# A change to a kernel

A Trainium2 kernel in raw Bass. Each change is traced through the code before it is run; then its result is given, and at the end why.

## The inputs

From the reference program:

~~~python
D_MODEL = 1024
BATCH = 1
SEQ = 512
DEPTH = 2
ATTN_HEADS = 8
HEAD_DIM = 64
ATTN_WIDTH = ATTN_HEADS * HEAD_DIM
DILATED_PATTERNS = ((128, 1), (512, 4), (2048, 16))
REL_BUCKETS = 32
REL_MAX_DISTANCE = 1024
SSD_HEADS = 16
SSD_HEADDIM = 64
SSD_INNER = SSD_HEADS * SSD_HEADDIM
SSD_GROUPS = 2
SSD_STATE = 128
SSD_XBC = SSD_INNER + 2 * SSD_GROUPS * SSD_STATE
SSD_CONV = 7
SSD_CHUNK = 128
SC_WIDTH = 512
SC_CONV = 3
MIX_WIDTH = ATTN_WIDTH + SSD_INNER + SC_WIDTH
N_IN = 3 * ATTN_WIDTH + SSD_INNER + SSD_XBC + 2 * SSD_HEADS + 3 * SC_WIDTH
D_FF = 2816
FFN_CONV = 3
EPS = 1e-6
NEG_INF = -1e30
kernel_name = "hybrid_dilated_ssd_shortconv_encoder"
_drawn_inputs = setup_inputs
def setup_inputs(seed: int = 0) -> dict:
    key = jax.random.key(seed)
    ks = jax.random.split(key, 24)
    nrm = lambda k, shape: jax.random.normal(k, shape, jnp.float32)
    dt0 = jnp.exp(jax.random.uniform(ks[8], (DEPTH, 2, SSD_HEADS), jnp.float32,
                                     math.log(1e-3), math.log(1e-1)))
    return {
        "x": nrm(ks[0], (BATCH, SEQ, D_MODEL)),
        "rel_table": 0.5 * nrm(ks[1], (REL_BUCKETS, ATTN_HEADS)),
        "norm1_g": 1.0 + 0.1 * nrm(ks[2], (DEPTH, D_MODEL)),
        "w_in": nrm(ks[3], (DEPTH, D_MODEL, N_IN)) * D_MODEL ** -0.5,
        "q_norm_g": 1.0 + 0.1 * nrm(ks[4], (DEPTH, HEAD_DIM)),
        "k_norm_g": 1.0 + 0.1 * nrm(ks[5], (DEPTH, HEAD_DIM)),
        "ssd_conv_w": nrm(ks[6], (DEPTH, SSD_CONV, SSD_XBC)) * SSD_CONV ** -0.5,
        "ssd_conv_b": 0.01 * nrm(ks[7], (DEPTH, SSD_XBC)),
        "ssd_dt_bias": dt0 + jnp.log(-jnp.expm1(-dt0)),
        "ssd_a_log": jnp.log(jax.random.uniform(ks[9], (DEPTH, 2, SSD_HEADS), jnp.float32, 1.0, 16.0)),
        "ssd_d": 1.0 + 0.1 * nrm(ks[10], (DEPTH, SSD_HEADS)),
        "ssd_norm_g": 1.0 + 0.1 * nrm(ks[11], (DEPTH, SSD_INNER)),
        "sc_conv_w": nrm(ks[12], (DEPTH, SC_CONV, SC_WIDTH)) * SC_CONV ** -0.5,
        "sc_conv_b": 0.01 * nrm(ks[13], (DEPTH, SC_WIDTH)),
        "w_out": nrm(ks[14], (DEPTH, MIX_WIDTH, D_MODEL)) * MIX_WIDTH ** -0.5,
        "norm2_g": 1.0 + 0.1 * nrm(ks[15], (DEPTH, D_MODEL)),
        "ffn_w_up": nrm(ks[16], (DEPTH, D_MODEL, 2 * D_FF)) * D_MODEL ** -0.5,
        "ffn_conv_w": nrm(ks[17], (DEPTH, FFN_CONV, 2 * D_FF)) * FFN_CONV ** -0.5,
        "ffn_conv_b": 0.01 * nrm(ks[18], (DEPTH, 2 * D_FF)),
        "ffn_w_down": nrm(ks[19], (DEPTH, D_FF, D_MODEL)) * D_FF ** -0.5,
    }
def setup_inputs(seed=0):
    import zlib
    import numpy as np
    out = dict(_drawn_inputs(seed))
    spreads = {}
    factors = {'q_norm_g': 6.744,
     'k_norm_g': 5.996,
     'ssd_conv_b': 3.958,
     'sc_conv_b': 8.0,
     'ffn_conv_b': 6.478}
    for name, (base, spread) in spreads.items():
        noise = np.random.default_rng([zlib.crc32(name.encode()), seed]).standard_normal(out[name].shape)
        drawn = base * np.exp(spread * noise) if base else spread * noise
        out[name] = __import__('jax').numpy.asarray(drawn.astype(out[name].dtype))
    for name, factor in factors.items():
        out[name] = (out[name] * factor).astype(out[name].dtype)
    return out
~~~

## The kernel

This version passes the check below. Parts that the changes do not touch are left out, as marked.

~~~python
import math
from contextlib import ExitStack
import numpy as np
import concourse.bass as bass
from concourse import mybir
F32, F32R = mybir.dt.float32, mybir.dt.float32r
ACT, ALU = mybir.ActivationFunctionType, mybir.AluOpType
P = 128
D_MODEL, SEQ, DEPTH = 1024, 512, 2
HEADS, HEAD_DIM = 8, 64
PATTERNS = ((128, 1), (512, 4), (2048, 16))
BUCKETS, MAX_DISTANCE = 32, 1024
SSD_HEADS, SSD_GROUPS = 16, 2
SSD_TAPS, D_FF = 7, 2816
EPS, NEG = 1e-6, -1e30
ATTN_W, SSD_W, SC_W = 512, 1024, 512
KT = D_MODEL // P
QT = SEQ // P
CHUNK = KT * P
FF_T = D_FF // P
DOWN_C = -(-FF_T // KT)
DIR = 32
# ... lines 23 to 25 left out
C_DT, C_OUT = 44, 46
# ... lines 27 to 39 left out
PA_N1, PA_N2, PA_QG, PA_KG = _cols(KT), _cols(KT), _cols(1), _cols(1)
PA_CONV7, PA_D, PA_SNG = _cols(12 * 8), _cols(8), _cols(8)
PA_SC, PA_FF = _cols(4 * 4), _cols(2 * FF_T * 4)
PA_DTB, PA_ALOG = _cols(64), _cols(64)
PA_N = _at
# ... lines 45 to 50 stand in the diff
    def __call__(self, ins):
        ins.then_inc(self.sem, 1)
        self.n += 1
        self.eng.wait_ge(self.sem, self.value())
    def value(self):
        return self.n if self.turn is None else self.turn[0] * self.turn[1] + self.n
# ... lines 57 to 62 left out
def build_trunk(nc, a):
# ... lines 64 to 66 left out
    def sem(name):
        return ctx.enter_context(nc.semaphore(name))
# ... lines 69 to 79 left out
    X = sb("x_stream", [P, KT, SEQ])
    CON = sb("constants", [P, len(CONSTS), P])
    con = {n: CON[:, i, :] for i, n in enumerate(CONSTS)}
# ... lines 83 to 87 left out
    WLO = sb("w_lo", [P, 2, CHUNK], F32R)
    T = sb("t_normed", [P, 2, SEQ])
    SQ = sb("squares", [P, 2, SEQ])
    RSTD = sb("rstd", [P, SEQ])
    DT = sb("dt", [P, QT, 64])
    DA = sb("dt_a", [P, QT, 64])
    SM = sb("small", [P, 4, QT * 64])
    EW = sb("decays", [P, QT, P])
    WS = sb("state_weights", [P, QT, 64])
    AS = sb("cumsum_columns", [P, QT, 64])
# ... lines 98 to 108 left out
    PTS, BIAS = o1["probs_t"], o1["bias_t"]
    XT, BT, CSHI, CSLO, EA = (o1[n] for n in ("x_tok", "b_tok", "cs_hi", "cs_lo", "exp_cs"))
    o2 = overlay(
        "region_m",
        [("ff_hi", [P, FF_T, SEQ], F32R), ("ff_lo", [P, FF_T, SEQ], F32R), ("ff_gate", [P, 2, SEQ], F32),
         ("ff_val", [P, 2, SEQ], F32), ("ff_silu", [P, SEQ], F32), ("ff_prod", [P, SEQ], F32)],
        [("mh_ssd", [P, 8, SEQ], F32R), ("ml_ssd", [P, 8, SEQ], F32R), ("mh_at", [P, 4, SEQ], F32R),
         ("ml_at", [P, 4, SEQ], F32R), ("mh_sc", [P, 4, SEQ], F32R), ("ml_sc", [P, 4, SEQ], F32R)],
        [("z", [P, 8, SEQ], F32), ("xc", [P, 8, SEQ], F32), ("q", [P, 4, SEQ], F32), ("k", [P, 4, SEQ], F32),
         ("qk_sq", [P, 8, SEQ], F32), ("bc", [P, 4, SEQ], F32), ("v", [P, QT, ATTN_W], F32),
# ... lines 119 to 125 stand in the diff
    )
# ... lines 127 to 137 stand in the diff
    scratch = nc.dram_tensor("bias_rows", [HEADS, P, REL], F32).ap()
    layer_go = sem("layer_go")
    x_stored = sem("x_stored")
    con_landed, x_landed, setup_landed = sem("con_landed"), sem("x_landed"), sem("setup_landed")
    idr_done, eps_done = sem("idr_done"), sem("eps_done")
    bias_mm, bias_row, bias_stored = sem("bias_mm"), sem("bias_row"), sem("bias_stored")
    first_cleared = layer_end = sem("layer_end")
    par_landed = sem("par_landed")
    w_landed = [sem("w_landed0"), sem("w_landed1")]
    w_hi, w_lo = sem("w_hi"), sem("w_lo")
    w_used = sem("w_used")
    evac = [sem("evac0"), sem("evac1")]
    dve_step = sem("dve_step")
    sq_done, ss_done, ln_done, root_done = sem("sq_done"), sem("ss_done"), sem("ln_done"), sem("root_done")
    t_done = sem("t_done")
    n_hi, n_lo = sem("n_hi"), sem("n_lo")
    x_added = sem("x_added")
    tap_first, silu_done = sem("tap_first"), sem("silu_done")
    qk_sq, qk_ss, qk_ln, qk_root, qk_norm = (sem(n) for n in ("qk_sq", "qk_ss", "qk_ln", "qk_root", "qk_norm"))
    v_copied = sem("v_copied")
    cx_tap, sc_hi, sc_lo = sem("cx_tap"), sem("sc_hi_done"), sem("sc_lo_done")
# ... lines 159 to 171 stand in the diff
        return PAR[:, col:col + n] if isinstance(col, int) else PAR[:, bass.ds(col, n)]
    def tile_of(tensor, t):
        if isinstance(t, int):
            return tensor[:, t, :]
        return tensor[:, bass.ds(t, 1), :].rearrange("p a s -> p (a s)")
    def column(d, h):
        return d * DIR + h
    def direction_chunk(j):
        d, i = j % 2, j // 2
        return d, (i if d == 0 else QT - 1 - i)
    def rms_hi(name, k):
        if name in ("norm1", "norm2"):
# ... lines 184 to 190 stand in the diff
        sp.dma_start(CON[:, :, :], a["constants"]).then_inc(con_landed, 16)
        sp.dma_start(X[:, :, :], a["x_t"].rearrange("(k p) s -> p k s", p=P)).then_inc(x_landed, 16)
        sp.dma_start(o2["onehot"][:, :], a["onehot"]).then_inc(setup_landed, 16)
        sp.dma_start(o2["log_count"][:, :], a["log_count"]).then_inc(setup_landed, 16)
        sp.dma_start(o2["table"][:, :], a["rel_table"]).then_inc(setup_landed, 16)
        sp.wait_ge(bias_row, 2)
        sp.dma_start(scratch, o2["bias_row"][:, :].unsqueeze(1).to_broadcast([HEADS, P, REL])).then_inc(bias_stored, 16)
        def load(src, row, b, chunk, n=CHUNK, first=False):
            if not first:
                sp.wait_ge(w_lo, chunk - 1)
# ... lines 201 to 242 left out
    def _(pool):
        g = nc.gpsimd
        def w_low(b, done):
            pool.wait_ge(w_hi, done)
            g.tensor_tensor(WLO[:, b, :], W[:, b, :], WHI[:, b, :].bitcast(F32), ALU.subtract).then_inc(w_lo, 1)
        def low_next(first, count):
            with pool.Fori(0, count // 2) as i:
                for b in range(2):
                    w_low(b, i * 2 + (first + b + 3))
        def rms_low(name, dst):
            for k in range(RMS_TILES[name]):
                at = RMS_BASE[name] + k
                pool.wait_ge(n_hi, at + 1)
                g.tensor_tensor(dst(k), T[:, at % 2, :], rms_hi(name, k).bitcast(F32), ALU.subtract).then_inc(n_lo, 1)
        with pool.Fori(0, DEPTH) as layer:
# ... lines 258 to 260 left out
            pool.sem_inc(ff_lo, 1)
# ... lines 262 to 265 left out
            with pool.Fori(0, 2) as i:
                for j in range(6):
                    w_low(j % 2, i * 6 + (C_SC + j + 3))
                    if j % 3 == 2:
                        t = i * 2 + j // 3
                        pool.wait_ge(sc_hi, t + 2)
                        g.tensor_tensor(tile_of(o2["ml_sc"], t), SCP[:, :], tile_of(o2["mh_sc"], t).bitcast(F32),
                                        ALU.subtract).then_inc(sc_lo, 1)
# ... lines 274 to 279 stand in the diff
                    n, col = grp * 6 + j, column(d, 8 * grp)
                    pool.wait_ge(ws_done, 1)
                    pool.wait_ge(tok_copied, 8)
                    if n >= 2:
                        pool.wait_ge(st_mm, n - 1)
                    g.tensor_tensor(XS[:, j % 2, :].rearrange("p (h e) -> p h e", e=64),
# ... lines 286 to 303 stand in the diff
                    w_low(j % 2, i * 4 + (C_UP + j + 3))
                    if j % 2 == 1:
                        t = i * 2 + j // 2
                        pool.wait_ge(ff_hi, t + 2)
                        g.tensor_tensor(tile_of(FLO, t), FP[:, :], tile_of(FHI, t).bitcast(F32), ALU.subtract)\
                            .then_inc(ff_lo, 1)
            low_next(C_DOWN, DOWN_C * KT - 2)
            pool.drain().then_inc(layer_end, 1)
    @block.scalar
    def _(act):
        sc = nc.scalar
        def w_high(b, landed):
            act.wait_ge(w_landed[b], landed)
            sc.activation(WHI[:, b, :], W[:, b, :], ACT.Copy).then_inc(w_hi, 1)
# ... lines 318 to 337 stand in the diff
        act.wait_ge(eps_done, 2)
        act.wait_ge(x_landed, 16)
        with act.Fori(0, DEPTH) as layer:
            act.wait_ge(layer_go, layer + 1)
# ... lines 342 to 348 stand in the diff
                    act.wait_ge(silu_done, acc_read)
                col = tile * 8 + PA_CONV7
                sc.activation(ACC7[:, b, :], bank(b), ACT.Identity, bias=par(col + 7), scale=par(col + 3)).then_inc(tap_first, 1)
            def silu(b, dst, done):
                act.wait_ge(evac[b], done)
                sc.activation(dst, ACC7[:, b, :], ACT.Silu).then_inc(silu_done, 1)
# ... lines 355 to 389 left out
            with act.Fori(0, 2) as i:
                for j in range(6):
                    t = i * 2 + j // 3
                    high_next(C_SC + j, i, 6)
                    if j % 3 == 0:
                        act.wait_ge(evac[j % 2], i * 3 + (N_SC + j - 2) // 2 + 1)
                        sc.activation(SCC[:, :], bank(j % 2), ACT.Copy).then_inc(evac[j % 2], 1)
                    if j % 3 == 1:
                        act.wait_ge(evac[j % 2], i * 3 + ((N_SC + j) // 2 + 1))
                        act.wait_ge(sc_hi, t + 1)
                        sc.activation(SCA[:, :], CX[:, :], ACT.Identity, bias=par(t * 4 + (PA_SC + 3)),
                                      scale=par(t * 4 + (PA_SC + 1))).then_inc(cx_tap, 1)
            for b in range(2):
                high_next(C_DT + b)
            act.wait_ge(dt_x, 1)
            sc.activation(SM[:, 1, :], SM[:, 1, :], ACT.Exp).then_inc(dt_e, 1)
# ... lines 406 to 411 stand in the diff
                if h >= 2:
                    act.wait_ge(at_pv, h - 1)
                sc.activation(PTS[:, h % 2, :, qt * P:qt * P + P], bank(4 + u % 2).rearrange("p (j i) -> p j i", i=P),
                              ACT.Copy).then_inc(at_ptc, 1)
            def at_out(t):
                act.wait_ge(at_pv, 2 * t + 2)
                sc.activation(o2["mh_at"][:, t, :], bank(6 + t % 2), ACT.Copy).then_inc(at_hi, 1)
# ... lines 419 to 429 left out
            at_out(HEADS // 2 - 1)
            act.wait_ge(cs_mm, 1)
            sc.activation(T[0:64, 0, :], BANK[0:64, 2, :], ACT.Copy).then_inc(cs_row, 1)
# ... lines 433 to 440 stand in the diff
                    dst, src = XT[:, n // 2, (n % 2) * 512:(n % 2) * 512 + 512], bank(5 + n % 2)
# ... lines 442 to 464 stand in the diff
                    high_next(C_UP + j, i, 4)
                    sc.activation((FG, FV)[j % 2][:, pb, :], bank(j % 2), ACT.Identity, bias=par(col + 3), scale=par(col + 1))\
                        .then_inc(ff_tap, 1)
                    if j % 2 == 1:
                        act.wait_ge(evac[0], t + (N_UP // 2 + 1))
                        act.wait_ge(ff_hi, t + 1)
                        sc.activation(FS[:, :], FG[:, pb, :], ACT.Silu).then_inc(ff_silu, 1)
# ... lines 472 to 476 left out
    def _(dve):
# ... lines 478 to 487 left out
        with dve.Fori(0, DEPTH) as layer:
# ... lines 489 to 493 left out
            step = Steps(dve, dve_step)
            def rms(name, src, gain):
                base = RMS_BASE[name]
                dve.wait_ge(root_done, list(RMS_BASE).index(name) + 1)
                for k in range(RMS_TILES[name]):
                    if base + k >= 2:
                        dve.wait_ge(n_lo, base + k - 1)
                    v.scalar_tensor_tensor(T[:, k % 2, :], src(k), par(gain + k), RSTD[:, :], ALU.mult, ALU.mult)\
                        .then_inc(t_done, 1)
            def taps(acc, src, col, offsets, last=None):
                for m, (tap, o) in enumerate(offsets):
                    lo, hi = max(0, -o), SEQ - max(0, o)
                    ins = v.scalar_tensor_tensor(acc[:, lo:hi], src[:, lo + o:hi + o], par(col + tap), acc[:, lo:hi],
# ... lines 507 to 519 left out
            for n in range(8):
                dve.wait_ge(evac[n % 2], (N_QK + n) // 2 + 1)
                src = tile_of((Q, K)[n // 4], n % 4)
                v.tensor_tensor(QKSQ[:, n, :], src, src, ALU.mult).then_inc(qk_sq, 1)
            for n in range(8):
                dve.wait_ge(qk_root, 1)
                src = tile_of((Q, K)[n // 4], n % 4)
# ... lines 527 to 545 left out
            dve.wait_ge(w_used, C_OUT)
            for c in range(QT):
                step(v.tensor_tensor(SM[:, 0, 64 * c:64 * c + 64], BANK[:, 2 + c, 0:64], par(PA_DTB, 64), ALU.add))
            dtf = DT[:, :, :].rearrange("p c n -> p (c n)")
# ... lines 550 to 552 left out
            v.tensor_tensor(SM[:, 1, :], SM[:, 1, :], dtf, ALU.subtract).then_inc(dt_x, 1)
            dve.wait_ge(dt_e, 1)
            v.tensor_scalar(SM[:, 2, :], SM[:, 1, :], 1.0, None, ALU.add).then_inc(dt_w, 1)
            dve.wait_ge(dt_w, 1)
            step(v.tensor_scalar(SM[:, 0, :], SM[:, 2, :], 1.0, None, ALU.subtract))
            step(v.tensor_scalar(daf, SM[:, 0, :], 0.0, None, ALU.is_equal))
            step(v.tensor_tensor(SM[:, 0, :], SM[:, 0, :], daf, ALU.add))
            step(v.reciprocal(SM[:, 0, :], SM[:, 0, :]))
            dve.wait_ge(dt_ln, 1)
            step(v.tensor_tensor(SM[:, 3, :], SM[:, 3, :], daf, ALU.add))
# ... lines 563 to 568 stand in the diff
            def at_neg_max(u):
                h, qt = u // 4, u % 4
                dve.wait_ge(at_qk, u + 1)
# ... lines 572 to 574 left out
                at = SEQ - P - P * qt
                v.tensor_tensor_reduce(S[:, u % 2, :], bank(2 + u % 2), BIAS[:, h % 2, at:at + SEQ], scale=-1.0, scalar=3e38,
                                       op0=ALU.add, op1=ALU.min, accum_out=NEGMAX[:, u % 4:u % 4 + 1]).then_inc(at_neg, 1)
            def at_normalize(u):
                dve.wait_ge(at_exp, u + 1)
                col = slice(u % 4, u % 4 + 1)
                step(v.reciprocal(RDEN[:, col], DEN[:, col]))
                v.tensor_scalar(PR[:, u % 2, :], PR[:, u % 2, :], RDEN[:, col], None, ALU.mult).then_inc(at_p, 1)
# ... lines 583 to 592 left out
                    at_low(u // 8 - 1)
            at_low(HEADS // 2 - 1)
            dve.wait_ge(cs_hi, 1)
# ... lines 596 to 631 stand in the diff
                    v.tensor_tensor(chunks(CB[:, d, :]), chunks(bank(6)),
                                    con[("le", "ge")[d]].unsqueeze(1).to_broadcast([P, QT, P]), ALU.mult).then_inc(cb_done, 1)
                dve.wait_ge(cb_done, 2 * grp + 2)
                for j in range(6):
                    (d, c), i, n = direction_chunk(j), j // 2, 6 * grp + j
                    if i == 0:
                        dve.wait_ge(st_mm, n + 1)
# ... lines 639 to 645 stand in the diff
                                         SIN[:, d, i - 1, :].rearrange("p (h e) -> p h e", e=64),
                                         EW[:, c, col:col + 8].unsqueeze(2).to_broadcast([P, 8, 64]), ALU.mult))
                    dve.wait_ge(st_mm, n + 1)
                    v.tensor_tensor(SIN[:, d, i, :], bank(j % 2), T[:, d, :], ALU.add).then_inc(sin_done, 1)
                h0 = 8 * grp
                seg(h0)
                for hh in range(8):
                    if hh < 7:
                        seg(h0 + hh + 1)
                    weigh(h0 + hh)
# ... lines 656 to 665 stand in the diff
                for j in range(4):
                    b, pb, t = j % 2, j // 2, i * 2 + j // 2
                    dve.wait_ge(ff_tap, i * 4 + (j + 1))
                    taps((FG, FV)[b][:, pb, :], bank(b), i * 16 + (PA_FF + 4 * j), [(0, -1), (2, 1)], last=evac[b])
                    if b == 1:
                        dve.wait_ge(evac[b], t + (N_UP // 2 + 1))
                        dve.wait_ge(ff_silu, t + 1)
                        dve.wait_ge(ff_lo, t + 1)
# ... lines 674 to 676 left out
            with dve.Fori(0, KT // 2) as i:
                for b in range(2):
                    dve.wait_ge(w_used, i * (2 * DOWN_C) + (C_DOWN + DOWN_C * (b + 1)))
                    v.tensor_tensor(tile_of(X, i * 2 + b), bank(b), tile_of(X, i * 2 + b), ALU.add).then_inc(evac[b], 1)
            dve.drain().then_inc(layer_end, 1)
    @block.tensor
    def _(pe):
        mm, transpose = nc.tensor.matmul, nc.tensor.transpose
# ... lines 685 to 690 left out
        def products(out, blocks, start, stop):
            for k, (whi, wlo, hhi, hlo) in enumerate(blocks):
                for p, (l, r) in enumerate(((whi, hhi), (whi, hlo), (wlo, hhi))):
                    ins = mm(out, l, r, start=start and k == 0 and p == 0, stop=stop and k == len(blocks) - 1 and p == 2)
            return ins
        def chunk_blocks(b, hs, n=KT):
            at = [slice(P * k, P * k + P) for k in range(n)]
            return [(WHI[:, b, at[k]], WLO[:, b, at[k]], *hs(k)) for k in range(n)]
        def normed(k):
            return HHI[:, k, :], HLO[:, k, :]
        def tiles(c0, n0, count):
            with pe.Fori(0, count // 2) as i:
                for b in range(2):
                    pe.wait_ge(w_lo, i * 2 + (c0 + b + 1))
# ... lines 705 to 721 stand in the diff
                products(bank(b), chunk_blocks(b, normed), True, True).then_inc(w_used, 1)
            tiles(2, 2, C_QK - 2)
            tiles(C_QK, N_QK, 8)
            for j in range(4):
                pe.wait_ge(w_lo, C_V + j + 1)
                for c in range(QT):
                    at = slice(P * c, P * c + P)
                    blocks = [(HHI[:, 2 * j + k, at], HLO[:, 2 * j + k, at], WHI[:, j % 2, 512 * k:512 * k + 512],
                               WLO[:, j % 2, 512 * k:512 * k + 512]) for k in range(2)]
                    ins = products(bank(2 + c), blocks, j == 0, j == 3)
                ins.then_inc(w_used, 1)
            for n in range(8):
# ... lines 734 to 736 left out
                mm(bank(6 + n % 2), con["headones"], QKSQ[:, n, :], start=True, stop=True).then_inc(qk_ss, 1)
# ... lines 738 to 740 left out
            for j in range(2):
                pe.wait_ge(w_lo, C_DT + j + 1)
                for c in range(QT):
                    at = slice(P * c, P * c + P)
                    blocks = [(HHI[:, 4 * j + k, at], HLO[:, 4 * j + k, at], WHI[:, j, 64 * k:64 * k + 64],
                               WLO[:, j, 64 * k:64 * k + 64]) for k in range(4)]
                    ins = products(BANK[:, 2 + c, 0:64], blocks, j == 0, j == 1)
# ... lines 748 to 755 left out
            def turn(u):
# ... lines 757 to 759 left out
                for j in range(QT):
                    ins = transpose(BANK[:, 4 + u % 2, P * j:P * j + P], PR[:, u % 2, P * j:P * j + P], con["ident"])
                ins.then_inc(at_tr, 1)
            def pv(h):
                t, half = h // 2, 64 * (h % 2)
# ... lines 765 to 767 left out
                for j in range(QT):
                    ins = mm(BANK[half:half + 64, 6 + t % 2, :], V[:, j, 64 * h:64 * h + 64], PTS[:, h % 2, j, :],
# ... lines 770 to 784 left out
            for c in range(QT):
                for d in range(2):
                    ins = mm(BANK[DIR * d:DIR * d + DIR, 2, P * c:P * c + P], DA[:, c, DIR * d:DIR * d + DIR],
                             con[("le", "ge")[d]], start=True, stop=True)
            ins.then_inc(cs_mm, 1)
            for c in range(QT):
# ... lines 791 to 793 left out
                ins = mm(BANK[:, 4, P * c + 64:P * c + P], con["ones"], DA[:, c, :], start=True, stop=True)
            ins.then_inc(dec_mm, 1)
            pe.wait_ge(cs_row, 1)
            for c in range(QT):
                ins = transpose(BANK[:, 3, 64 * c:64 * c + 64], T[0:64, 0, P * c:P * c + P], con["ident"][0:64, 0:64])
            ins.then_inc(cs_tr, 1)
            for n in range(10):
                if n >= 2:
                    pe.wait_ge(tok_copied, n - 1)
                for m in range(4):
                    if n < 8:
                        src = XC[:, 4 * (n % 2) + m, P * (n // 2):P * (n // 2) + P]
                    else:
                        c = 2 * (n - 8) + m // 2
                        src = BC[:, m % 2, P * c:P * c + P]
                    ins = transpose(BANK[:, 5 + n % 2, P * m:P * m + P], src, con["ident"])
# ... lines 810 to 833 stand in the diff
                        ins = mm(BANK[:, d, P * c:P * c + P], SIN[:, d, i, at], BC[:, 2 + grp, P * c:P * c + P],
                                 start=True, stop=True)
                ins.then_inc(yo_mm, 1)
            pe.wait_ge(cs_lo, 1)
            pe.wait_ge(cs_col, 1)
            pe.wait_ge(dec_exp, 1)
# ... lines 840 to 852 stand in the diff
                    pe.wait_ge(xs_done, n + 1)
                    if j >= 2:
                        pe.wait_ge(sin_done, n - 1)
                    mm(bank(j % 2), BT[:, c, P * grp:P * grp + P], XS[:, j % 2, :], start=True, stop=True).then_inc(st_mm, 1)
# ... lines 857 to 888 stand in the diff
                        products(bank(b), chunk_blocks(s, lambda k: (FHI[:, KT * j + k, :], FLO[:, KT * j + k, :]), n),
                                 j == 0, j == DOWN_C - 1).then_inc(w_used, 1)
            pe.drain().then_inc(layer_end, 1)
    ctx.close()
def _blocks(w, n_blocks):
    layers, rows, cols = w.shape
    k = rows // P
    chunks = -(-k // n_blocks)
    b = w.reshape(layers, k, P, cols // P, P).transpose(0, 3, 2, 1, 4)
    if chunks * n_blocks != k:
        b = np.concatenate([b, np.zeros(b.shape[:3] + (chunks * n_blocks - k, P), b.dtype)], axis=3)
    b = b.reshape(layers, cols // P, P, chunks, n_blocks * P).transpose(0, 1, 3, 2, 4)
    return np.ascontiguousarray(b.reshape(layers, cols // P * chunks, P, n_blocks * P))
# ... lines 902 to 917 left out
    return np.ascontiguousarray(np.stack([made[n] for n in CONSTS], axis=1).astype(np.float32))
def kernel(x, rel_table, norm1_g, w_in, q_norm_g, k_norm_g, ssd_conv_w, ssd_conv_b, ssd_dt_bias, ssd_a_log, ssd_d,
# ... lines 920 to 927 left out
    sc = np.stack([_blocks(m, KT) for m in (wc, wxin, wb)], axis=2).reshape(DEPTH, 12, P, CHUNK)
# ... lines 929 to 935 left out
    def columns(m):
# ... lines 937 to 942 left out
    conv_ff = np.stack(np.split(conv_ff, 2, axis=2), axis=3)
    params = np.concatenate([p.reshape(DEPTH, P, -1) for p in (
        columns(f(norm1_g)[:, None]), columns(f(norm2_g)[:, None]),
        np.concatenate([f(q_norm_g)] * 2, axis=1)[:, :, None], np.concatenate([f(k_norm_g)] * 2, axis=1)[:, :, None],
        conv7, columns(np.repeat(f(ssd_d), SSD_W // SSD_HEADS, axis=1)[:, None]), columns(f(ssd_norm_g)[:, None]),
        conv_sc, conv_ff,
# ... lines 949 to 960 stand in the diff
    arrays = {n: np.ascontiguousarray(m) for n, m in arrays.items()}
    nc = bacc.Bacc("TRN2", target_bir_lowering=False, num_devices=1)
    aps = {n: nc.dram_tensor(n, m.shape, mybir.dt.from_np(m.dtype), kind="ExternalInput").ap() for n, m in arrays.items()}
    aps["out_t"] = nc.dram_tensor("out_t", (D_MODEL, SEQ), F32, kind="ExternalOutput").ap()
# ... lines 965 to 967 left out
~~~

## The check

Each version is built for the chip and then run in the instruction-level simulator with its race detector on. The run must end, and the outputs must be finite and agree with the reference within bounds. A version can fail by a data race, a semaphore race, a deadlock, NaN or inf, wrong values, a read of memory that it has not written, or a refusal by the build. The simulator fills memory that was never written with NaN and refuses most reads of bytes that still belong to an earlier tile.

## Change 1, to the kernel above

~~~diff
--- before.py
+++ after.py
@@ -45,6 +45,9 @@
 CONSTS = ("ident", "ones", "le", "ge", "gt", "lt", "headones")
 RMS_BASE = {"norm1": 0, "ssd0": 8, "ssd1": 12, "norm2": 16}
 RMS_TILES = {"norm1": KT, "ssd0": 4, "ssd1": 4, "norm2": KT}
+OUT_ORDER = [(m, j) for j in range(2) for m in range(6)] + [(m, j) for m in (6, 7) for j in range(2)]
+def x_ready(k):
+    return OUT_ORDER.index((k, 1)) + 1
 class Steps:
     def __init__(self, eng, sem):
         self.eng, self.sem, self.n, self.turn = eng, sem, 0, None
@@ -119,7 +122,7 @@
          ("conv_acc", [P, 2, SEQ], F32), ("sc_c", [P, SEQ], F32), ("sc_cx", [P, SEQ], F32),
          ("sc_acc", [P, SEQ], F32), ("sc_prod", [P, SEQ], F32)],
         [("pad_a", [P, 36, SEQ], F32), ("cb", [P, 2, SEQ], F32), ("s_in", [P, 2, 3, SEQ], F32),
-         ("x_scaled", [P, 2, SEQ], F32), ("e", [P, 2, 2, SEQ], F32)],
+         ("x_scaled", [P, 2, SEQ], F32), ("e", [P, 2, 2, SEQ], F32), ("g", [P, 2, SEQ], F32)],
         [("pad_b", [P, 40, SEQ], F32), ("scores", [P, 2, SEQ], F32), ("probs", [P, 2, SEQ], F32)],
         [("pad_c", [P, 42, SEQ], F32), ("onehot", [BUCKETS, REL], F32), ("log_count", [HEADS, REL], F32), ("table", [BUCKETS, HEADS], F32),
          ("bias_row", [HEADS, REL], F32)],
@@ -127,11 +130,11 @@
     FHI, FLO, FG, FV, FS, FP = (o2[n] for n in ("ff_hi", "ff_lo", "ff_gate", "ff_val", "ff_silu", "ff_prod"))
     Z, XC, Q, K, QKSQ, BC, V = (o2[n] for n in ("z", "xc", "q", "k", "qk_sq", "bc", "v"))
     ACC7, SCC, CX, SCA, SCP = (o2[n] for n in ("conv_acc", "sc_c", "sc_cx", "sc_acc", "sc_prod"))
-    CB, SIN, XS, E = (o2[n] for n in ("cb", "s_in", "x_scaled", "e"))
+    CB, SIN, XS, E, G = (o2[n] for n in ("cb", "s_in", "x_scaled", "e", "g"))
     S, PR = o2["scores"], o2["probs"]
     def mixed(part, k):
-        where = "at" if k < 4 else "ssd" if k < 12 else "sc"
-        return o2[f"m{part}_{where}"][:, k - (0 if k < 4 else 4 if k < 12 else 12), :]
+        where = "at" if k < 4 else "sc" if k < 8 else "ssd"
+        return o2[f"m{part}_{where}"][:, k - (0 if k < 4 else 4 if k < 8 else 8), :]
     BANK = ctx.enter_context(nc.psum_tensor("banks", [P, 8, SEQ], F32))
     def bank(i):
         return BANK[:, i, :]
@@ -159,13 +162,15 @@
     bias_landed = [sem("bias_landed0"), sem("bias_landed1")]
     at_qk, at_neg, at_exp, at_p = sem("at_qk"), sem("at_neg"), sem("at_exp"), sem("at_p")
     at_tr, at_ptc, at_pv, at_hi, at_lo = sem("at_tr"), sem("at_ptc"), sem("at_pv"), sem("at_hi"), sem("at_lo")
-    dt_x, dt_e, dt_w, dt_ln, a_exp, da_done = (sem(n) for n in ("dt_x", "dt_e", "dt_w", "dt_ln", "a_exp", "da_done"))
+    dt_x, dt_e, dt_w, dt_ln, a_exp, dt_done, lndt_done, da_done = (
+        sem(n) for n in ("dt_x", "dt_e", "dt_w", "dt_ln", "a_exp", "dt_done", "lndt_done", "da_done"))
     cs_mm, cs_row, cs_hi, cs_lo, cs_tr, cs_col = (sem(n) for n in ("cs_mm", "cs_row", "cs_hi_done", "cs_lo_done", "cs_tr", "cs_col"))
     dec_mm, dec_exp, ws_done = sem("dec_mm"), sem("dec_exp"), sem("ws_done")
     tok_tr, tok_copied = sem("tok_tr"), sem("tok_copied")
     cb_mm, cb_done, xs_done, st_mm, sin_done = (sem(n) for n in ("cb_mm", "cb_done", "xs_done", "st_mm", "sin_done"))
-    ab_mm, seg_done, clamp_done, e_done, ea_done = (sem(n) for n in ("ab_mm", "seg_done", "clamp_done", "e_done", "ea_done"))
-    g_done, gs_done, y_mm, yo_mm, y_comb = (sem(n) for n in ("g_done", "gs_done", "y_mm", "yo_mm", "y_comb"))
+    ab_mm, seg_done, e_done, ea_done = (sem(n) for n in ("ab_mm", "seg_done", "e_done", "ea_done"))
+    g_done, gs_done, y_mm, yo_mm, y_read, t_read, y_comb = (
+        sem(n) for n in ("g_done", "gs_done", "y_mm", "yo_mm", "y_read", "t_read", "y_comb"))
     ff_tap, ff_silu, ff_hi, ff_lo = (sem(n) for n in ("ff_tap", "ff_silu_done", "ff_hi_done", "ff_lo_done"))
     last_cleared = ff_lo
     def par(col, n=1):
@@ -184,7 +189,7 @@
             return HHI[:, k, :]
         return o2["mh_ssd"][:, 4 * int(name[-1]) + k, :]
     def rms_bank(name):
-        return bank(6 if name[0] == "n" else 0)
+        return bank(7 if name == "ssd1" else 6)
     block = ctx.enter_context(nc.Block())
     @block.sync
     def _(sp):
@@ -274,6 +279,11 @@
             for b in range(2):
                 w_low(b, C_DT + b + 3)
             pool.wait_ge(sc_lo, 5)
+            def output(t):
+                pool.wait_ge(y_read, t + 1)
+                g.tensor_tensor(XC[:, t, 0:SEQ - P], XC[:, t, 0:SEQ - P], T[:, 1, 0:SEQ - P], ALU.add).then_inc(t_read, 1)
+                pool.wait_ge(t_read, t + 1)
+                g.tensor_tensor(Z[:, t, :], Z[:, t, :], XC[:, t, :], ALU.mult).then_inc(y_comb, 1)
             for grp in range(SSD_GROUPS):
                 for j in range(6):
                     d, c = direction_chunk(j)
@@ -286,18 +296,20 @@
                                     XT[:, c, 512 * grp:512 * grp + 512].rearrange("p (h e) -> p h e", e=64),
                                     WS[:, c, col:col + 8].unsqueeze(2).to_broadcast([P, 8, 64]), ALU.mult)\
                         .then_inc(xs_done, 1)
-                for hh in range(8 + 1):
+                for hh in range(8):
                     h = 8 * grp + hh
-                    if hh < 8:
-                        for d in range(2):
-                            pool.wait_ge(seg_done, 2 * h + d + 1)
-                            g.tensor_scalar(E[:, d, h % 2, :], E[:, d, h % 2, :], 0.0, None, ALU.min).then_inc(clamp_done, 1)
-                    if hh >= 1:
-                        pool.wait_ge(g_done, h)
-                        g.tensor_tensor(E[:, 0, (h - 1) % 2, :], E[:, 0, (h - 1) % 2, :], E[:, 1, (h - 1) % 2, :], ALU.add)\
-                            .then_inc(gs_done, 1)
-                rms_low(f"ssd{grp}", lambda k: o2["ml_ssd"][:, 4 * grp + k, :])
-            low_next(C_OUT, 2 * KT)
+                    pool.wait_ge(g_done, h + 1)
+                    if h >= 2:
+                        pool.wait_ge(y_mm, h - 1)
+                    g.tensor_tensor(G[:, h % 2, :], E[:, h % 2, 0, :], E[:, h % 2, 1, :], ALU.add).then_inc(gs_done, 1)
+                    if hh % 2 == 0 and hh:
+                        output(h // 2 - 1)
+                output(4 * grp + 3)
+            rms_low("ssd0", lambda k: o2["ml_ssd"][:, k, :])
+            for b in range(2):
+                w_low(b, C_OUT + b + 3)
+            rms_low("ssd1", lambda k: o2["ml_ssd"][:, 4 + k, :])
+            low_next(C_OUT + 2, 2 * KT - 2)
             rms_low("norm2", lambda k: HLO[:, k, :])
             with pool.Fori(0, FF_T // 2) as i:
                 for j in range(4):
@@ -318,20 +330,19 @@
         def high_next(c, i=0, step=0):
             act.wait_ge(w_used, i * step + (c + 1))
             w_high(c % 2, i * (8 * step) + 16 * (c // 2 + 2))
-        def rms(name, src, mean_scale, ready=None):
-            base, n = RMS_BASE[name], RMS_TILES[name]
-            for k in range(n):
-                if ready is not None:
-                    ready(k)
-                if base + k >= 2:
-                    act.wait_ge(ss_done, base + k - 1)
-                sc.activation(SQ[:, k % 2, :], src(k), ACT.Square).then_inc(sq_done, 1)
-            act.wait_ge(ss_done, base + n)
+        def rms_square(name, k, src):
+            at = RMS_BASE[name] + k
+            if at >= 2:
+                act.wait_ge(ss_done, at - 1)
+            sc.activation(SQ[:, at % 2, :], src, ACT.Square).then_inc(sq_done, 1)
+        def rms_root(name, mean_scale):
+            act.wait_ge(ss_done, RMS_BASE[name] + RMS_TILES[name])
             sc.activation(RSTD[:, :], rms_bank(name), ACT.Ln, bias=EPSC[:, 0:1], scale=mean_scale).then_inc(ln_done, 1)
             act.wait_ge(ln_done, list(RMS_BASE).index(name) + 1)
             sc.activation(RSTD[:, :], RSTD[:, :], ACT.Exp, scale=-0.5).then_inc(root_done, 1)
-            for k in range(n):
-                act.wait_ge(t_done, base + k + 1)
+        def rms_high(name):
+            for k in range(RMS_TILES[name]):
+                act.wait_ge(t_done, RMS_BASE[name] + k + 1)
                 sc.activation(rms_hi(name, k), T[:, k % 2, :], ACT.Copy).then_inc(n_hi, 1)
         act.wait_ge(con_landed, 16)
         sc.activation(IDR[:, :], con["ident"], ACT.Copy).then_inc(idr_done, 1)
@@ -342,7 +353,10 @@
             act.nop(nofuse=True)
             act.wait_ge(par_landed, 16)
             w_high(0, 16)
-            rms("norm1", lambda k: X[:, k, :], 1.0 / D_MODEL)
+            for k in range(KT):
+                rms_square("norm1", k, X[:, k, :])
+            rms_root("norm1", 1.0 / D_MODEL)
+            rms_high("norm1")
             w_high(1, 16)
             def centre_tap(b, tile, acc_read=None):
                 if acc_read is not None:
@@ -406,6 +420,8 @@
             sc.activation(par(PA_ALOG, 64), par(PA_ALOG, 64), ACT.Exp).then_inc(a_exp, 1)
             act.wait_ge(dt_w, 1)
             sc.activation(SM[:, 3, :], SM[:, 2, :], ACT.Ln).then_inc(dt_ln, 1)
+            act.wait_ge(dt_done, 1)
+            sc.activation(SM[:, 2, :], SM[:, 2, :], ACT.Ln).then_inc(lndt_done, 1)
             def at_evac(u):
                 h, qt = u // 4, u % 4
                 act.wait_ge(at_tr, u + 1)
@@ -433,8 +449,6 @@
             sc.activation(CSHI[0:64, :], BANK[0:64, 2, :], ACT.Copy).then_inc(cs_hi, 1)
             act.wait_ge(dec_mm, 1)
             sc.activation(EW[:, :, :], bank(4).rearrange("p (c n) -> p c n", n=P), ACT.Exp).then_inc(dec_exp, 1)
-            act.wait_ge(cs_tr, 1)
-            sc.activation(AS[:, :, :], BANK[:, 3, 0:256].rearrange("p (c n) -> p c n", n=64), ACT.Copy).then_inc(cs_col, 1)
             for n in range(10):
                 act.wait_ge(tok_tr, n + 1)
                 if n < 8:
@@ -442,23 +456,35 @@
                 else:
                     dst, src = BT[:, 2 * (n - 8):2 * (n - 8) + 2, :], bank(5 + n % 2).rearrange("p (c n) -> p c n", n=256)
                 sc.activation(dst, src, ACT.Copy).then_inc(tok_copied, 1)
-            for grp in range(SSD_GROUPS):
-                for hh in range(8):
-                    h = 8 * grp + hh
-                    half = 64 * (h % 2)
-                    for d in range(2):
-                        if h >= 4:
-                            act.wait_ge(y_comb, h // 2 - 1)
-                        act.wait_ge(seg_done, 2 * h + d + 1)
-                        sc.activation(EA[half:half + 64, d, (h // 2) % 2, :], BANK[half:half + 64, 2 + 2 * (h % 2) + d, :],
-                                      ACT.Exp).then_inc(ea_done, 1)
-                        act.wait_ge(clamp_done, 2 * h + d + 1)
-                        sc.activation(E[:, d, h % 2, :], E[:, d, h % 2, :], ACT.Exp).then_inc(e_done, 1)
-                rms(f"ssd{grp}", lambda k: Z[:, 4 * grp + k, :], 1.0 / 512, lambda k: act.wait_ge(y_comb, 4 * grp + k + 1))
-            with act.Fori(0, KT) as i:
-                for b in range(2):
-                    high_next(C_OUT + b, i, 2)
-            rms("norm2", lambda k: X[:, k, :], 1.0 / D_MODEL, lambda k: act.wait_ge(x_added, k + 1))
+            for h in range(SSD_HEADS):
+                half = slice(64 * (h % 2), 64 * (h % 2) + 64)
+                act.wait_ge(seg_done, h + 1)
+                sc.activation(E[:, h % 2, :, :], E[:, h % 2, :, :], ACT.Exp).then_inc(e_done, 1)
+                if h >= 4:
+                    act.wait_ge(y_read, h // 2 - 1)
+                sc.activation(EA[half, (h // 2) % 2, :, :], BANK[half, 2 + 2 * (h % 2):4 + 2 * (h % 2), :], ACT.Exp)\
+                    .then_inc(ea_done, 1)
+            for t in range(8):
+                act.wait_ge(y_comb, t + 1)
+                rms_square(f"ssd{t // 4}", t % 4, Z[:, t, :])
+            rms_root("ssd0", 1.0 * SSD_GROUPS / SSD_W)
+            rms_high("ssd0")
+            high_next(C_OUT)
+            high_next(C_OUT + 1)
+            rms_root("ssd1", 1.0 * SSD_GROUPS / SSD_W)
+            rms_high("ssd1")
+            for n in range(2, 2 * KT):
+                high_next(C_OUT + n)
+                for k in range(KT):
+                    if x_ready(k) == n:
+                        act.wait_ge(x_added, k + 1)
+                        rms_square("norm2", k, X[:, k, :])
+            for k in range(KT):
+                if x_ready(k) >= 2 * KT:
+                    act.wait_ge(x_added, k + 1)
+                    rms_square("norm2", k, X[:, k, :])
+            rms_root("norm2", 1.0 / D_MODEL)
+            rms_high("norm2")
             with act.Fori(0, FF_T // 2) as i:
                 for j in range(4):
                     pb, t, col = j // 2, i * 2 + j // 2, i * 16 + (PA_FF + 4 * j)
@@ -563,6 +589,7 @@
             step(v.tensor_tensor(SM[:, 3, :], SM[:, 3, :], SM[:, 0, :], ALU.mult))
             step(v.tensor_tensor(SM[:, 3, :], SM[:, 3, :], SM[:, 1, :], ALU.mult))
             step(v.tensor_tensor(dtf, dtf, SM[:, 3, :], ALU.add))
+            v.tensor_scalar(SM[:, 2, :], dtf, 1e-37, None, ALU.max).then_inc(dt_done, 1)
             dve.wait_ge(a_exp, 1)
             v.scalar_tensor_tensor(DA[:, :, :], DT[:, :, :], -1.0, par(PA_ALOG, 64).unsqueeze(1).to_broadcast([P, QT, 64]),
                                    ALU.mult, ALU.mult).then_inc(da_done, 1)
@@ -596,36 +623,36 @@
             v.tensor_tensor(CSLO[0:64, :], BANK[0:64, 2, :], CSHI[0:64, :].bitcast(F32), ALU.subtract).then_inc(cs_lo, 1)
             dve.wait_ge(dec_exp, 1)
             v.tensor_tensor(WS[:, :, :], EW[:, :, 0:64], DT[:, :, :], ALU.mult).then_inc(ws_done, 1)
+            dve.wait_ge(cs_tr, 1)
+            dve.wait_ge(lndt_done, 1)
+            v.tensor_tensor(AS[:, :, :].rearrange("p c n -> p (c n)"), BANK[:, 3, 0:256], SM[:, 2, :], ALU.subtract)\
+                .then_inc(cs_col, 1)
             dve.wait_ge(cs_col, 1)
             def chunks(x):
                 return x.rearrange("p (c l) -> p c l", l=P)
             def seg(h):
-                for d in range(2):
-                    dve.wait_ge(ab_mm, 2 * h + d + 1)
-                    if h >= 2:
-                        dve.wait_ge(y_mm, h - 1)
-                    col = column(d, h)
-                    v.tensor_tensor(chunks(E[:, d, h % 2, :]), chunks(bank(2 + 2 * (h % 2) + d)),
-                                    AS[:, :, col:col + 1].to_broadcast([P, QT, P]), ALU.subtract).then_inc(seg_done, 1)
+                dve.wait_ge(ab_mm, h + 1)
+                if h >= 2:
+                    dve.wait_ge(gs_done, h - 1)
+                columns = AS[:, :, h:h + DIR + 1:DIR].rearrange("p c d -> p d c").unsqueeze(3).to_broadcast([P, 2, QT, P])
+                step(v.tensor_tensor(E[:, h % 2, :, :].rearrange("p d (c l) -> p d c l", l=P),
+                                     BANK[:, 2 + 2 * (h % 2):4 + 2 * (h % 2), :].rearrange("p d (c l) -> p d c l", l=P),
+                                     columns, ALU.subtract))
+                v.tensor_scalar(E[:, h % 2, :, :], E[:, h % 2, :, :], 80.0, None, ALU.min).then_inc(seg_done, 1)
             def weigh(h):
-                for d in range(2):
-                    dve.wait_ge(e_done, 2 * h + d + 1)
-                    for c in range(QT):
-                        at = slice(P * c, P * c + P)
-                        ins = v.scalar_tensor_tensor(E[:, d, h % 2, at], E[:, d, h % 2, at], DT[:, c, column(d, h):column(d, h) + 1],
-                                                     CB[:, d, at], ALU.mult, ALU.mult)
-                ins.then_inc(g_done, 1)
+                dve.wait_ge(e_done, h + 1)
+                v.tensor_tensor(E[:, h % 2, :, :], E[:, h % 2, :, :], CB[:, :, :], ALU.mult).then_inc(g_done, 1)
             def combine(t):
                 dve.wait_ge(y_mm, 2 * t + 2)
                 step(v.scalar_tensor_tensor(XC[:, t, :], XC[:, t, :], par(PA_D + t), bank(6 + t % 2), ALU.mult, ALU.add))
                 dve.wait_ge(yo_mm, t + 1)
-                dve.wait_ge(ea_done, 4 * t + 4)
+                dve.wait_ge(ea_done, 2 * t + 2)
                 spans = (slice(P, SEQ), slice(0, SEQ - P))
+                if t:
+                    dve.wait_ge(t_read, t)
                 for d in range(2):
-                    step(v.tensor_tensor(T[:, d, spans[d]], BANK[:, d, spans[d]], EA[:, d, t % 2, spans[d]], ALU.mult))
-                for d in range(2):
-                    step(v.tensor_tensor(XC[:, t, spans[d]], XC[:, t, spans[d]], T[:, d, spans[d]], ALU.add))
-                v.tensor_tensor(Z[:, t, :], Z[:, t, :], XC[:, t, :], ALU.mult).then_inc(y_comb, 1)
+                    step(v.tensor_tensor(T[:, d, spans[d]], BANK[:, d, spans[d]], EA[:, t % 2, d, spans[d]], ALU.mult))
+                v.tensor_tensor(XC[:, t, spans[0]], XC[:, t, spans[0]], T[:, 0, spans[0]], ALU.add).then_inc(y_read, 1)
             for grp in range(SSD_GROUPS):
                 dve.wait_ge(cb_mm, grp + 1)
                 for d in range(2):
@@ -639,7 +666,8 @@
                         v.tensor_copy(SIN[:, d, 0, :], bank(j % 2)).then_inc(sin_done, 1)
                         continue
                     if grp:
-                        dve.wait_ge(n_lo, RMS_BASE["ssd1"])
+                        dve.wait_ge(y_read, 4)
+                        dve.wait_ge(t_read, 4)
                     col = 64 + column(d, 8 * grp)
                     dve.wait_ge(sin_done, n - 1)
                     step(v.tensor_tensor(T[:, d, :].rearrange("p (h e) -> p h e", e=64),
@@ -656,10 +684,12 @@
                     if hh % 2 == 0 and hh:
                         combine((h0 + hh) // 2 - 1)
                 combine(4 * grp + 3)
+            dve.wait_ge(t_read, 8)
+            for grp in range(SSD_GROUPS):
                 rms(f"ssd{grp}", lambda k: Z[:, 4 * grp + k, :], PA_SNG + 4 * grp)
             for m in range(KT):
-                dve.wait_ge(w_used, C_OUT + 2 * m + 2)
-                v.tensor_tensor(X[:, m, :], bank(m % 2), X[:, m, :], ALU.add).then_inc(x_added, 1)
+                dve.wait_ge(w_used, C_OUT + OUT_ORDER.index((m, 1)) + 1)
+                v.tensor_tensor(X[:, m, :], bank(m % 6), X[:, m, :], ALU.add).then_inc(x_added, 1)
             rms("norm2", lambda k: X[:, k, :], PA_N2)
             with dve.Fori(0, FF_T // 2) as i:
                 step.enter(i, 6)
@@ -705,17 +735,14 @@
                     if n0:
                         pe.wait_ge(evac[b], i + n0 // 2)
                     products(bank(b), chunk_blocks(b, normed), True, True).then_inc(w_used, 1)
-        def rms(name, before=None):
-            base, n = RMS_BASE[name], RMS_TILES[name]
-            if before is not None:
-                before()
-            for k in range(n):
-                pe.wait_ge(sq_done, base + k + 1)
-                mm(rms_bank(name), con["ones"], SQ[:, k % 2, :], start=k == 0, stop=k == n - 1).then_inc(ss_done, 1)
+        def rms_sum(name, k):
+            pe.wait_ge(sq_done, RMS_BASE[name] + k + 1)
+            mm(rms_bank(name), con["ones"], SQ[:, k % 2, :], start=k == 0, stop=k == RMS_TILES[name] - 1).then_inc(ss_done, 1)
         with pe.Fori(0, DEPTH) as layer:
             pe.wait_ge(layer_go, layer + 1)
             pe.nop(nofuse=True)
-            rms("norm1")
+            for k in range(KT):
+                rms_sum("norm1", k)
             pe.wait_ge(n_lo, KT)
             for b in range(2):
                 pe.wait_ge(w_lo, b + 1)
@@ -810,24 +837,24 @@
                 ins.then_inc(tok_tr, 1)
             def row_sums(h):
                 if h >= 2:
-                    pe.wait_ge(seg_done, 2 * h - 2)
-                    pe.wait_ge(ea_done, 2 * h - 2)
+                    pe.wait_ge(ea_done, h - 1)
                 for d in range(2):
                     row = IDR[0:64, column(d, h):column(d, h) + 1].to_broadcast([64, P])
                     mm(bank(2 + 2 * (h % 2) + d), row, CSHI[0:64, :], start=True, stop=False)
-                    mm(bank(2 + 2 * (h % 2) + d), row, CSLO[0:64, :], start=False, stop=True).then_inc(ab_mm, 1)
+                    ins = mm(bank(2 + 2 * (h % 2) + d), row, CSLO[0:64, :], start=False, stop=True)
+                ins.then_inc(ab_mm, 1)
             def within(h):
                 t, half, grp = h // 2, 64 * (h % 2), h // 8
                 pe.wait_ge(gs_done, h + 1)
                 if t >= 2:
-                    pe.wait_ge(y_comb, t - 1)
+                    pe.wait_ge(y_read, t - 1)
                 for c in range(QT):
                     ins = mm(BANK[half:half + 64, 6 + t % 2, P * c:P * c + P], XT[:, c, 64 * h:64 * h + 64],
-                             E[:, 0, h % 2, P * c:P * c + P], start=True, stop=True)
+                             G[:, h % 2, P * c:P * c + P], start=True, stop=True)
                 ins.then_inc(y_mm, 1)
             def from_states(t):
                 grp, at = t // 4, slice(P * (t % 4), P * (t % 4) + P)
-                pe.wait_ge(y_comb, t) if t else None
+                pe.wait_ge(y_read, t) if t else None
                 for i in range(QT - 1):
                     for d in range(2):
                         c = i + 1 if d == 0 else QT - 2 - i
@@ -840,13 +867,11 @@
             for grp in range(SSD_GROUPS):
                 pe.wait_ge(tok_copied, 10)
                 if grp:
-                    pe.wait_ge(y_comb, 4 * grp)
+                    pe.wait_ge(y_read, 4 * grp)
                 for c in range(QT):
                     at = slice(P * c, P * c + P)
                     ins = mm(BANK[:, 6, at], BC[:, grp, at], BC[:, 2 + grp, at], start=True, stop=True)
                 ins.then_inc(cb_mm, 1)
-                if grp:
-                    pe.wait_ge(root_done, 1 + grp)
                 for j in range(6):
                     d, c = direction_chunk(j)
                     n = 6 * grp + j
@@ -857,32 +882,47 @@
                 pe.wait_ge(cb_done, 2 * grp + 2)
                 pe.wait_ge(sin_done, 6 * grp + 6)
                 row_sums(8 * grp)
+                row_sums(8 * grp + 1)
                 for hh in range(8):
                     h = 8 * grp + hh
-                    if hh < 7:
-                        row_sums(h + 1)
                     if hh % 2 == 0:
                         from_states(h // 2)
                     within(h)
-                rms(f"ssd{grp}", lambda: pe.wait_ge(y_comb, 4 * grp + 4))
-            pe.wait_ge(n_lo, RMS_BASE["norm2"])
+                    if hh < 6:
+                        row_sums(h + 2)
+            def out_products(n):
+                m, j = OUT_ORDER[n]
+                pe.wait_ge(w_lo, C_OUT + n + 1)
+                if m >= 6:
+                    pe.wait_ge(x_added, m - 5)
+                products(bank(m % 6), chunk_blocks(n % 2, lambda k: (mixed("h", 8 * j + k), mixed("l", 8 * j + k))),
+                         j == 0, j == 1).then_inc(w_used, 1)
             pe.wait_ge(sc_lo, 5)
             pe.wait_ge(at_lo, 4)
-            for m in range(KT):
-                if m >= 2:
-                    pe.wait_ge(x_added, m - 1)
-                for j in range(2):
-                    pe.wait_ge(w_lo, C_OUT + 2 * m + j + 1)
-                    products(bank(m % 2), chunk_blocks(j, lambda k: (mixed("h", 8 * j + k), mixed("l", 8 * j + k))),
-                             j == 0, j == 1).then_inc(w_used, 1)
-            rms("norm2")
+            pe.wait_ge(y_read, 8)
+            pe.wait_ge(ea_done, SSD_HEADS)
+            out_products(0)
+            for t in range(8):
+                rms_sum(f"ssd{t // 4}", t % 4)
+            for n in range(1, 2 * KT):
+                if n == 6:
+                    pe.wait_ge(n_lo, RMS_BASE["norm2"])
+                out_products(n)
+                for k in range(KT):
+                    if x_ready(k) == n:
+                        if k == 0:
+                            pe.wait_ge(ln_done, 2)
+                        rms_sum("norm2", k)
+            for k in range(KT):
+                if x_ready(k) >= 2 * KT:
+                    rms_sum("norm2", k)
             pe.wait_ge(n_lo, RMS_BASE["norm2"] + KT)
             tiles(C_UP, N_UP, 2 * FF_T)
-            pe.wait_ge(ff_lo, FF_T + 1)
             with pe.Fori(0, KT // 2) as i:
                 for b in range(2):
                     pe.wait_ge(evac[b], i + N_DOWN // 2)
                     for j in range(DOWN_C):
+                        pe.wait_ge(ff_lo, min(KT * (j + 1), FF_T) + 1)
                         s = (DOWN_C * b + j) % 2
                         pe.wait_ge(w_lo, i * (2 * DOWN_C) + (C_DOWN + DOWN_C * b + j + 1))
                         n = min(KT, FF_T - KT * j)
@@ -949,12 +989,14 @@
         rows(padded(f(ssd_dt_bias).reshape(DEPTH, 32))), rows(padded(f(ssd_a_log).reshape(DEPTH, 32))),
     )], axis=2)
     assert params.shape[2] == PA_N
+    w_o = np.concatenate([f(w_out)[:, :512], f(w_out)[:, 1536:], f(w_out)[:, 512:1536]], axis=1)
+    w_o = _blocks(w_o, KT)[:, [2 * m + j for m, j in OUT_ORDER]]
     onehot, log_count = _bias_constants()
     arrays = {
         "constants": _constants(), "x_t": f(x)[0].T, "onehot": onehot, "log_count": log_count,
         "rel_table": f(rel_table), "params": params,
         "w_in": win.reshape(-1, P, CHUNK), "w_dt": wd,
-        "w_out": _blocks(f(w_out), KT).reshape(-1, P, CHUNK),
+        "w_out": w_o.reshape(-1, P, CHUNK),
         "w_up": up.reshape(-1, P, CHUNK),
         "w_down": _blocks(f(ffn_w_down), KT).reshape(-1, P, CHUNK),
     }
~~~

### Trace

1. Hunks in order.
 - `OUT_ORDER`, `x_ready`: order of the 16 output-projection chunks.
 - Overlay: `g` [P,2,SEQ] after `e`. `mixed`: order at, sc, ssd.
 - Semaphores: new `dt_done`, `lndt_done`, `y_read`, `t_read`; `clamp_done` gone. `rms_bank`: bank 6, or 7 for ssd1.
 - Pool: clamp removed, sum goes to `G`, `output(t)` added, ssd lows moved behind both groups.
 - ACT: rms split in three, Ln of dt added, AS copy removed, paired exp, output loop unrolled.
 - DVE: `dt_done`, `AS` with ln dt, paired `seg`, shorter `weigh` and `combine`, new T waits.
 - PE: `row_sums` two ahead, sums interleaved with output products, `ff_lo` wait per j.
 - Host: `w_out` rows permuted.

2. Does `g` overlap live data or overflow? In 2 KiB units: pad 36, cb to 38, s_in to 44, x_scaled to 46, e to 50, g to 52. The ff variant ends at 22+22+2+2+1+1 = 50, so the region grows by at most 4 KiB. Printed fixed tensors: X 16, CON 3.5, WLO 8 (W and WHI presumably like it, 24 together), T 4, SQ 4, RSTD 2, SM 4, EW 2, DT, DA, WS, AS 1 each, PAR about 1.8; near 66 KiB. Region 104 KiB and o1 about 32 KiB give some 202 against the 208 KiB the Trainium skill gives. Some declarations are left out, so an exact total cannot be formed. G's bytes 50..52 lie above every other printed variant that is live.

3. ln dt. `SM[:,2]` is read by ACT Ln (`dt_ln`) and by a stepped DVE subtract. DVE waits `dt_ln` before the later steps, then writes max(dtf,1e-37) and increments `dt_done`; ACT's in-place Ln follows that wait. The write therefore trails both readers. `AS` = bank 3 columns 0:256 minus `SM[:,2]`, both ordered c, n with 64 per chunk; one PSUM and one SBUF input. It waits `cs_tr` and `lndt_done`, and PE's first row sum waits `cs_col`.

4. Does raising the clamp to 80 give inf or a wrong value? seg = cs_l − cs_s + ln dt, so exp equals dt times the decay. In the masked triangle it is at most exp(80), about 5.5e34, times a CB that was multiplied by an exact 0. Finite times zero is 0. The removed DT factor is supplied by the exponent. Padding columns are also finite, since the maximum keeps the input of Ln above 0.

5. Shapes. `h:h+DIR+1:DIR` gives columns h and h+32; at h=15 these are 15 and 47, below 64. The operand becomes [P,2,4,128] with steps 32, 64, 0: three free dims, within the three 3-D patterns the Trainium skill on DVE scalar operands names for tensor_tensor. Reading two PSUM banks in one VectorE instruction is allowed by the skill's errata notes.

6. E and G reuse. `seg(h)` waits `gs_done` h−1, hence Pool's sum of h−2 is finished. Pool waits `g_done` h+1 and `y_mm` h−1, so `within(h-2)` has left G slot h%2. ACT reads the score banks only after `seg_done` h+1, which follows a stepped DVE read; `row_sums(h)` waits `ea_done` h−1. Thus banks 2–3 and 4–5 have one user at a time. EA slot t%2 is rewritten after `y_read` t−1.

7. Can the head loop lock? hh=0: row sums 0 and 1 precede `within(0)`. DVE runs seg(0), seg(1), weigh(0); Pool sums; PE proceeds. hh=4: `from_states(2)` waits `y_read` 2, which is combine(1), after weigh(4) and seg(5). `row_sums(5)` was issued at hh=3 and needs `ea_done` 4; combine(1) needs `y_mm` 4, `yo_mm` 2, `ea_done` 4, `t_read` 1, all earlier. hh=6: combine(2) needs `t_read` 2, from Pool's output(1) at hh=4. ACT at h=6 waits `y_read` 2. Last: combine(7) needs `y_mm` 16, `t_read` 7. Every wait points backwards.

8. T and XC between DVE and Pool. combine(t) writes T after `t_read` t. Pool's `t_read` follows its own `y_read` wait, so it also covers DVE's last read of `T[:,0]`. Pool's multiply waits for its own add. DVE adds the span 128..512 before `y_read`, Pool the span 0..384 after. Group 1's state updates write T only after `t_read` 4; rms waits `t_read` 8.

9. Did removing `root_done` before the group 1 state products expose banks 0 and 1? The ssd sums now use 6 and 7, and PE waits `y_read` 4, after combine(3) read both banks. Bank 6 is reused for CB under the same wait and released by `cb_done`. At the end `y_read` 8 and `ea_done` 16 release banks 0–7.

10. mh_ssd starts at 0 over z, ml_ssd at 8 over xc. Could high parts destroy Z for ssd1? Index 4*grp+k is the same tile: ssd0 touches Z[0..3], after the squares of all eight and after `t_done`. XC tiles were finished by Pool before `y_comb`. Nothing live is overwritten.

11. Output chain, first trips. C_OUT=46; Pool's `w_low(b, C_DT+b+3)` already gave `w_lo` 47 and 48. PE does product 0, eight sums, product 1; ACT squares need `ss_done` 7 at the start, met by norm1. ACT does root and highs of ssd0, then `high_next(46)`, `high_next(47)` on `w_used` 47, 48. Pool makes ssd0 lows, then `w_lo` 49, 50, then ssd1 lows, the rest 14. ACT replaces RSTD for ssd1 only after `t_done` 12. Product 4 needs `w_lo` 51, behind the ssd1 lows, which wait on nothing PE has yet to do.

12. Middle and last. `x_ready` = 7..12, 14, 16. At n=7 ACT's `high_next` waits product 7, squares X[0] after `x_added` 1; PE sums after product 7 and `ln_done` 2, which frees bank 6. n=12 uses bank 0 after `x_added` 1, n=14 bank 1 after `x_added` 2. k=6 square (at 22) needs `ss_done` 21, made at n=11. k=7 falls in the trailing loop. norm2 lows then gate the first FFN tile, so banks 0 and 1 are read by then.

13. j=0 for n 0..5 uses only at and sc tiles, guarded by `at_lo` 4 and `sc_lo` 5; n=6 waits `n_lo` 16 before ssd. The host concatenation 0:512, 1536:, 512:1536 matches `mixed`, and index 2m+j matches `_blocks`.

14. The down projection's waits are 9, 17, 23 for `ff_lo`, which starts at 1 and rises after each low part; each low part follows its high part. Tiles 0..7, 8..15, 16..21 are covered.

15. Weighing: the riskiest new access is Pool reading `T[:,1]` beside DVE's next combine; `dve.wait_ge(t_read, t)` closes it. The remaining doubt is the space total and the broadcast operand in `seg`. The forecast is a pass.

Verdict before the run: it passes the check (chance of passing: 82 in 100).

### Result

The version passed the check.

## Why change 1 passed

A near version produced NaN or inf:

~~~text
NonfiniteError: dt.float32@sb_e_set:[[2048, 128], [1, 1024]]_acted has 158 nonfinite elements, 0.12054443359375%
~~~

From that version to this one:

~~~diff
--- before.py
+++ after.py
@@ -636,11 +636,11 @@
                     dve.wait_ge(gs_done, h - 1)
                 columns = AS[:, :, h:h + DIR + 1:DIR].rearrange("p c d -> p d c").unsqueeze(3).to_broadcast([P, 2, QT, P])
-                v.tensor_tensor(E[:, h % 2, :, :].rearrange("p d (c l) -> p d c l", l=P),
-                                BANK[:, 2 + 2 * (h % 2):4 + 2 * (h % 2), :].rearrange("p d (c l) -> p d c l", l=P),
-                                columns, ALU.subtract).then_inc(seg_done, 1)
+                step(v.tensor_tensor(E[:, h % 2, :, :].rearrange("p d (c l) -> p d c l", l=P),
+                                     BANK[:, 2 + 2 * (h % 2):4 + 2 * (h % 2), :].rearrange("p d (c l) -> p d c l", l=P),
+                                     columns, ALU.subtract))
+                v.tensor_scalar(E[:, h % 2, :, :], E[:, h % 2, :, :], 80.0, None, ALU.min).then_inc(seg_done, 1)
             def weigh(h):
                 dve.wait_ge(e_done, h + 1)
-                v.scalar_tensor_tensor(E[:, h % 2, :, :], E[:, h % 2, :, :], 3e38, CB[:, :, :], ALU.min, ALU.mult)\
-                    .then_inc(g_done, 1)
+                v.tensor_tensor(E[:, h % 2, :, :], E[:, h % 2, :, :], CB[:, :, :], ALU.mult).then_inc(g_done, 1)
             def combine(t):
                 dve.wait_ge(y_mm, 2 * t + 2)
~~~

The likeliest break is `E`. For each head `seg` subtracts the column of cumulative sums less ln dt from the row of cumulative sums, for every pair in a chunk. In the half that `CB` zeroes, the difference can be positive and can grow. Previously Pool clamped at 0 before the exponential. With ln dt folded in, the new line `v.tensor_scalar(E[:, h % 2, :, :], E[:, h % 2, :, :], 80.0, None, ALU.min).then_inc(seg_done, 1)` bounds the exponent, and ACT's Exp waits for `seg_done`. Its results stay at or below about 5.5e34, and finite times an exact 0 is 0.

The near version lacked that line: its subtraction incremented `seg_done` directly and the limit `3e38, CB[:, :, :], ALU.min, ALU.mult` stood in `weigh`, after Exp. The message names `sb_e_set`, suffix `_acted`, 1024 elements on 128 partitions: one E slot, both directions, with 158 of 131072 elements nonfinite, 0.1205 %. Bounding the exponent before Exp removed them, so they are overflows of Exp; by the code only the masked half lets the exponent grow that far.

The deciding rule is the message's: nonfinite values are refused in the intermediate itself, so a later min cannot rescue them. By the code that min would give 3e38 times 0 on a chip; not run.

The trace in hindsight. The forecast was right. Step 4 decided it: the exponent is limited before Exp, so "Finite times zero is 0", which is the property the near version's message shows being lost.

Recounted: `x_ready` gives 7 to 12, 14, 16; the `ff_lo` waits are 9, 17, 23; product 4 waits `w_lo` 51; the k=6 square waits `ss_done` 21.

Step 2 rested on left-out declarations for the o1 size and some fixed tensors; the pass settles the space doubt of step 15 and the broadcast operand of `seg` for the build and simulator only.

To carry over. When a masked decay's exponential is regrouped, check that the exponent is bounded before Exp writes its result, not only before the masked product, since this check refuses a nonfinite intermediate.
